# A change to a kernel

A Trainium2 kernel in Tile for eight cores. Each change is traced through the code before it is run; then its result is given, and at the end why.

## The inputs

From the reference program:

~~~python
D_MODEL = 1024
BATCH = 1
SEQ = 256
DEPTH = 2
HEAD_DIM = 64
N_HEADS_A = D_MODEL // (2 * HEAD_DIM)
N_HEADS_B = D_MODEL // (2 * HEAD_DIM)
N_KV_B = max(1, N_HEADS_B // 4)
GROUP_B = N_HEADS_B // N_KV_B
MIX_WIDTH = (N_HEADS_A + N_HEADS_B) * HEAD_DIM
DILATED_CONFIGS = ((128, 1), (512, 4), (2048, 16))
SWA_RADIUS = 128
N_BUCKETS = 32
MAX_DISTANCE = 1024
D_FF = ((8 * D_MODEL // 3 + 127) // 128) * 128
PLE_DIM = 256
EPS = 1e-6
QBLOCK = 128
NEG = -1e30
QKV_WIDTHS = (N_HEADS_A * HEAD_DIM, N_HEADS_A * HEAD_DIM, N_HEADS_A * HEAD_DIM,
              N_HEADS_B * HEAD_DIM, N_KV_B * HEAD_DIM, N_KV_B * HEAD_DIM)
QKV_WIDTH = sum(QKV_WIDTHS)
kernel_name = "hybrid_dilated_swa_macaron_encoder"
_drawn_inputs = setup_float32
def setup_float32(seed: int = 0) -> dict:
    key = jax.random.key(0)
    ks = jax.random.split(key, 20)
    f32 = jnp.float32
    def nrm(k, shape):
        return jax.random.normal(k, shape, f32)
    def w(k, shape, fan_in):
        return nrm(k, shape) * fan_in ** -0.5
    def gain(k, shape):
        return 1.0 + 0.05 * nrm(k, shape)
    return {
        "x": nrm(ks[0], (BATCH, SEQ, D_MODEL)),
        "p": nrm(ks[1], (DEPTH, BATCH, SEQ, PLE_DIM)),
        "rel_bias": 0.5 * nrm(ks[2], (N_BUCKETS, N_HEADS_A + N_HEADS_B)),
        "norm_ffn1": gain(ks[3], (DEPTH, D_MODEL)),
        "ffn1_w_in": w(ks[4], (DEPTH, D_MODEL, 2 * D_FF), D_MODEL),
        "ffn1_w_out": w(ks[5], (DEPTH, D_FF, D_MODEL), D_FF),
        "norm_mix": gain(ks[6], (DEPTH, D_MODEL)),
        "w_qkv": w(ks[7], (DEPTH, D_MODEL, QKV_WIDTH), D_MODEL),
        "q_norm_a": gain(ks[8], (DEPTH, HEAD_DIM)),
        "k_norm_a": gain(ks[9], (DEPTH, HEAD_DIM)),
        "q_norm_b": gain(ks[10], (DEPTH, HEAD_DIM)),
        "k_norm_b": gain(ks[11], (DEPTH, HEAD_DIM)),
        "sink_b": 0.5 * nrm(ks[12], (DEPTH, N_HEADS_B)),
        "w_o": w(ks[13], (DEPTH, MIX_WIDTH, D_MODEL), MIX_WIDTH),
        "norm_ffn2": gain(ks[14], (DEPTH, D_MODEL)),
        "ffn2_w_in": w(ks[15], (DEPTH, D_MODEL, 2 * D_FF), D_MODEL),
        "ffn2_w_out": w(ks[16], (DEPTH, D_FF, D_MODEL), D_FF),
        "norm_ple": gain(ks[17], (DEPTH, D_MODEL)),
        "w_ple_gate": w(ks[18], (DEPTH, D_MODEL, D_MODEL), D_MODEL),
        "w_ple_proj": w(ks[19], (DEPTH, PLE_DIM, D_MODEL), PLE_DIM),
    }
def setup_float32(seed=0):
    import zlib
    import numpy as np
    out = dict(_drawn_inputs(seed))
    spreads = {}
    factors = {'norm_mix': 3.77,
     'q_norm_a': 8.0,
     'k_norm_a': 8.0,
     'q_norm_b': 8.0,
     'k_norm_b': 8.0,
     'sink_b': 8.0,
     'norm_ple': 4.935}
    for name, (base, spread) in spreads.items():
        noise = np.random.default_rng([zlib.crc32(name.encode()), seed]).standard_normal(out[name].shape)
        drawn = base * np.exp(spread * noise) if base else spread * noise
        out[name] = __import__('jax').numpy.asarray(drawn.astype(out[name].dtype))
    for name, factor in factors.items():
        out[name] = (out[name] * factor).astype(out[name].dtype)
    return out
def setup_inputs():
    return {k: jnp.asarray(v).astype(jnp.bfloat16) for k, v in setup_float32(0).items()}
~~~

## The kernel

This version passes the check below. Lines that stand in the diff are not repeated here, as marked.

~~~python
import math
import numpy as np
import concourse.bass as bass
import concourse.tile as tile
from concourse import mybir
F = mybir.ActivationFunctionType
A = mybir.AluOpType
AX = mybir.AxisListType
BF = mybir.dt.bfloat16
F32 = mybir.dt.float32
F16 = mybir.dt.float16
I32 = mybir.dt.int32
U16 = mybir.dt.uint16
# ... lines 14 to 20 stand in the diff
def input_shard_spec():
    return {
        "ffn1_w_out": (None, ALL, None),
        "ffn2_w_out": (None, ALL, None),
        "w_o": (None, None, ALL),
        "w_ple_gate": (None, None, ALL),
        "w_ple_proj": (None, None, ALL),
    }
def _buckets():
    rel = np.arange(512) - 255
    n = np.abs(rel)
    nf = np.maximum(n, 1).astype(np.float32)
    large = 8 + (np.log(nf / np.float32(8)) / np.float32(math.log(128.0)) * np.float32(8)).astype(np.int32)
    large = np.minimum(large, 15)
    b = np.where(rel > 0, 16, 0) + np.where(n < 8, n, large)
    one = np.zeros((32, 512), np.float32)
    one[b, np.arange(512)] = 1.0
    return one
def _masks():
    i = np.arange(256)[:, None]
    j = np.arange(256)[None, :]
    d = np.abs(i - j)
    n = (d <= 64).astype(np.int32) + ((i - j) % 4 == 0) + ((i - j) % 16 == 0)
    a = np.where(n > 0, np.log(np.maximum(n, 1).astype(np.float64)), NEG)
    b = np.where(d <= 128, 0.0, NEG)
# ... lines 46 to 56 stand in the diff
        tp = es.enter_context(tc.sbuf_pool(name="temps", bufs=2))
        ps_gu = es.enter_context(tc.psum_pool(name="ps_gu", bufs=3))
# ... lines 59 to 124 stand in the diff
            kv = spid // 4
# ... lines 126 to 180 stand in the diff
        V.tensor_copy(gains[:], gps[:])
# ... lines 182 to 209 stand in the diff
            return st
        def half_rstd(st):
# ... lines 212 to 229 stand in the diff
            th = tp.tile([P, FF], F32, name="th")
# ... lines 231 to 238 stand in the diff
                T.transpose(tps[0:n, k, :], act[:, k * P : k * P + n], ident16[:])
            actT = tp.tile([P, 3, P], F16, name="actT")
            S.copy(actT[:, 0:2, :], tps[:, 0:2, :])
            V.tensor_copy(actT[0:96, 2, :], tps[0:96, 2, :])
            part = tp.tile([P, 8, P], F16, name="part")
            for q in range(2):
                fo = ps_fo.tile([P, 4, P], F32, name="fo", tag="fo")
                for m in range(4):
                    c = (4 * q + m) * P
                    for k in range(3):
                        n = min(P, FF - k * P)
                        T.matmul(
# ... lines 251 to 330 stand in the diff
            V.tensor_scalar(kT[:, h, :], tps[:, 1, :], kgf[:, l : l + 1], None, op0=A.mult)
# ... lines 332 to 364 stand in the diff
                for a in range(2):
                    T.transpose(tps[:, kt, a, :], p[:, a, kt * P : (kt + 1) * P], ident16[:])
            S.copy(pT[:, 0], tps[:, 0])
            V.tensor_copy(pT[:, 1], tps[:, 1])
# ... lines 369 to 401 stand in the diff
                V.tensor_copy(snkf[:, l : l + 1], snk[:, bass.ds(vpid + 8 * l, 1)])
            scr = nc.dram_tensor("bias_scratch", [2, P, 512], BF)
            for a in range(2):
                tab = tp.tile([32, P], BF, name="tab")
                V.tensor_copy(tab[:], rel[:, bass.ds(vpid + 8 * a, 1)].broadcast_to([32, P]))
                gp = ps_gu.tile([P, 512], F32, name="gp", tag="gu")
# ... lines 408 to 480 stand in the diff
~~~

## The check

Each version is built for the chip and then run in the instruction-level simulator with its race detector on. The run must end, and the outputs must be finite and agree with the reference within bounds. A version can fail by a data race, a semaphore race, a deadlock, NaN or inf, wrong values, a read of memory that it has not written, or a refusal by the build. The simulator fills memory that was never written with NaN and refuses most reads of bytes that still belong to an earlier tile. Tile gives a tile its slot at its first write; tiles of one tag take their slots in the order in which the code first writes them, while other ready work may be reordered; a deadlock over slots is found when the kernel is built. The race detector takes semaphore waits and drains, with what follows from them, as order. Queue order serves between TensorE's matmuls and transposes, except in the row-tile case below; on another engine it does not order a compute instruction's write after an earlier compute instruction's read, whatever the distance. It also counts as data races, when nothing orders them, two engines on one PSUM bank and 32-partition quadrant, reads included; two matmuls from different row tiles of one tiling mode into one bank and quadrant; and two Pool instructions in which different Q7 cores both read or both write the same 16 partitions, the cores being counted from each operand's start partition. A wait on an engine's compute instruction covers its earlier compute instructions. Most reads of SBUF or PSUM bytes last written under another tensor's name are refused, padding included.

## Change 1, to the kernel above

~~~diff
--- before.py
+++ after.py
@@ -14,7 +14,7 @@
 P = 128
 EPS = 1e-6
 NEG = -1e30
-XW = 264
+LW = 136
 FF = 352
 GROUPS = [list(range(8))]
 ALL = ("core_a", "core_b", "hbm")
@@ -46,11 +46,13 @@
     m = np.stack([a, b], axis=1).astype(np.float32)
     return np.ascontiguousarray(m.reshape(2, 128, 2, 256).transpose(1, 0, 2, 3))
 def kernel(tc, ins, outs):
+    import contextlib
+    import ml_dtypes
     nc = tc.nc
     V, S, T, G, SP = nc.vector, nc.scalar, nc.tensor, nc.gpsimd, nc.sync
     spid = SP.partition_id()
     vpid = V.partition_id()
-    import contextlib
+    bf16 = ml_dtypes.bfloat16
     with contextlib.ExitStack() as es:
         cp = es.enter_context(tc.sbuf_pool(name="const", bufs=1))
         wp = es.enter_context(tc.sbuf_pool(name="weights", bufs=1))
@@ -59,66 +61,55 @@
         ps_fo = es.enter_context(tc.psum_pool(name="ps_fo", bufs=2))
         ps_tr = es.enter_context(tc.psum_pool(name="ps_tr", bufs=1))
         ps_sm = es.enter_context(tc.psum_pool(name="ps_sm", bufs=2))
-        every = []
+        KINDS = ["a1", "hi", "lo", "ao", "x2", "a2", "xp", "xo"]
+        every = {}
         for l in range(2):
-            for st in range(7):
-                wide = st == 1
-                dt = U16 if wide else BF if (l == 1 and st == 6) else F16
+            for kd in KINDS:
+                dt = {"hi": BF, "lo": U16}.get(kd, F16)
+                if l == 1 and kd == "xo":
+                    dt = BF
                 for h in range(2):
-                    every.append(cp.tile([P, 8, XW if wide else P], dt, name=f"every{l}{st}{h}"))
+                    every[l, kd, h] = cp.tile([P, 8, LW if kd == "lo" else P], dt, name=f"every_{kd}{l}{h}")
+        slots = {key: i for i, key in enumerate(every)}
         cc = es.enter_context(
-            tc.collective(replica_groups=GROUPS, shared_outs=[e[:] for e in every], sems=28)
+            tc.collective(replica_groups=GROUPS, shared_outs=[e[:] for e in every.values()], sems=len(every))
         )
-        count = [0]
-        def gather(msg):
-            i = count[0]
-            count[0] += 1
-            inc = cc.remote_dma_broadcast_einops(
-                every[i][:], msg[:], remote_sem=cc.sems[i], repeat="R p f -> S p R f"
-            )
-            cc.wait_inc(cc.sems[i], inc, acquire=[every[i][:]])
-            return every[i]
-        def alltoall(src):
-            i = count[0]
-            count[0] += 1
-            inc = cc.remote_dma_broadcast_einops(
-                every[i][:], src[:], remote_sem=cc.sems[i], rearrange="R p S f -> S p R f"
-            )
-            cc.wait_inc(cc.sems[i], inc, acquire=[every[i][:]])
-            return every[i]
-        xr = cp.tile([P, 2, 1024], BF, name="xr")
-        for h in range(2):
-            SP.dma_start(out=xr[:, h, :], in_=ins["x"][0, h * P : (h + 1) * P, :])
-        nrm = cp.tile([64, P], BF, name="nrm")
-        for n, key in enumerate(["norm_ffn1", "norm_mix", "norm_ffn2", "norm_ple"]):
-            S.dma_start(
-                out=nrm[16 * n : 16 * (n + 1), :], in_=ins[key][:, :].rearrange("l (k p) -> (l k) p", p=P)
-            )
-        rel = cp.tile([32, 16], BF, name="rel")
-        S.dma_start(out=rel[:], in_=ins["rel_bias"][:, :])
-        import ml_dtypes
-        onehot_d = nc.inline_tensor(_buckets().astype(ml_dtypes.bfloat16), name="onehot_const")
-        mask_d = nc.inline_tensor(_masks(), name="mask_const")
-        ident_d = nc.inline_tensor(np.eye(128, dtype=np.float32).astype(ml_dtypes.bfloat16), name="ident_const")
-        identf_d = nc.inline_tensor(np.eye(128, dtype=np.float32), name="identf_const")
-        ident = cp.tile([P, P], BF, name="ident")
-        S.dma_start(out=ident[:], in_=ident_d[:, :])
+        def exchange(key, src, **pattern):
+            dst, sem = every[key], cc.sems[slots[key]]
+            inc = cc.remote_dma_broadcast_einops(dst[:], src[:], remote_sem=sem, **pattern)
+            cc.wait_inc(sem, inc, acquire=[dst[:]])
+            return dst
+        def gather(l, kd, h, msg):
+            return exchange((l, kd, h), msg, repeat="R p f -> S p R f")
+        def alltoall(l, kd, h, src):
+            return exchange((l, kd, h), src, rearrange="R p S f -> S p R f")
+        es.enter_context(tc.manual_schedule())
+        pending = []
+        SYNC = mybir.DependencyInfo(mybir.DependencyClass.Sync, mybir.DependencyReason.DATA)
+        def later(out, src):
+            pending.append((out, src))
+        def pace(n, after=None):
+            for _ in range(min(n, len(pending))):
+                out, src = pending.pop(0)
+                d = SP.dma_start(out=out, in_=src)
+                if after is not None:
+                    tc.add_manual_dep(d.ins, after.ins.name, SYNC, reason="pace the loads")
         W = {}
         def load_in(l, f):
             w = W["in", l, f] = wp.tile([P, 8, 2 * FF], BF, name=f"win{l}{f}", tag="win", bufs=3)
             src = ins[f"ffn{f}_w_in"][l].rearrange("(k p) c -> p k c", p=P)
             for k in range(0, 8, 2):
                 for g in range(2):
-                    SP.dma_start(
-                        out=w[:, k : k + 2, g * FF : (g + 1) * FF],
-                        in_=src[:, k : k + 2, bass.ds(spid * FF + g * 2816, FF)],
+                    later(
+                        w[:, k : k + 2, g * FF : (g + 1) * FF],
+                        src[:, k : k + 2, bass.ds(spid * FF + g * 2816, FF)],
                     )
         def load_out(l, f):
             w = W["out", l, f] = wp.tile([P, 3, 1024], BF, name=f"wout{l}{f}", tag="wout", bufs=3)
             src = ins[f"ffn{f}_w_out"][l]
             for k in range(3):
                 n = min(P, FF - k * P)
-                SP.dma_start(out=w[0:n, k, :], in_=src[k * P : k * P + n, :])
+                later(w[0:n, k, :], src[k * P : k * P + n, :])
         def load_qkv(l):
             w = W["qkv", l] = wp.tile([P, 8, 384], BF, name=f"wqkv{l}")
             src = ins["w_qkv"][l].rearrange("(k p) c -> p k c", p=P)
@@ -126,55 +117,81 @@
             for j, at in enumerate(
                 [spid * 64, spid * 64 + 1536, spid * 64 + 512, kv * 64 + 2048, spid * 64 + 1024, kv * 64 + 2176]
             ):
-                SP.dma_start(out=w[:, :, j * 64 : (j + 1) * 64], in_=src[:, :, bass.ds(at, 64)])
+                later(w[:, :, j * 64 : (j + 1) * 64], src[:, :, bass.ds(at, 64)])
         def load_o(l):
             w = W["o", l] = wp.tile([P, 8, P], BF, name=f"wo{l}")
             for a in range(2):
-                SP.dma_start(
-                    out=w[64 * a : 64 * (a + 1), :, :],
-                    in_=ins["w_o"][l, 512 * a : 512 * (a + 1)].rearrange("(k p) c -> p k c", p=64),
+                later(
+                    w[64 * a : 64 * (a + 1), :, :],
+                    ins["w_o"][l, 512 * a : 512 * (a + 1)].rearrange("(k p) c -> p k c", p=64),
                 )
-        def load_ple(l):
+        def load_gate(l):
             w = W["gate", l] = wp.tile([P, 8, P], BF, name=f"wgate{l}")
-            SP.dma_start(out=w[:], in_=ins["w_ple_gate"][l].rearrange("(k p) c -> p k c", p=P))
-        load_in(0, 1)
-        load_out(0, 1)
+            src = ins["w_ple_gate"][l].rearrange("(k p) c -> p k c", p=P)
+            for k in range(0, 8, 4):
+                later(w[:, k : k + 4, :], src[:, k : k + 4, :])
+        def load_pp(l):
+            later(pr[:, l], ins["p"][l, 0].rearrange("(t p) c -> p t c", p=P))
+            later(wproj[:, l], ins["w_ple_proj"][l].rearrange("(k p) c -> p k c", p=P))
+        onehot_d = nc.inline_tensor(_buckets().astype(bf16), name="onehot_const")
+        mask_d = nc.inline_tensor(_masks(), name="mask_const")
+        ident_d = nc.inline_tensor(np.eye(128, dtype=np.float32).astype(bf16), name="ident_const")
+        identf_d = nc.inline_tensor(np.eye(128, dtype=np.float32), name="identf_const")
+        ident = cp.tile([P, P], BF, name="ident")
+        nrm = cp.tile([64, P], BF, name="nrm")
+        rel = cp.tile([32, 16], BF, name="rel")
         onehot = cp.tile([32, 512], BF, name="onehot")
-        S.dma_start(out=onehot[:], in_=onehot_d[:, :])
         qg = cp.tile([P, 2], BF, name="qg")
         kg = cp.tile([P, 2], BF, name="kg")
+        snk = cp.tile([P, 16], BF, name="snk")
+        identf = cp.tile([P, P], F32, name="identf")
+        pr = cp.tile([P, 2, 2, 256], BF, name="pr")
+        wproj = cp.tile([P, 2, 2, P], BF, name="wproj")
+        bias = cp.tile([P, 2, 2, 256], F32, name="bias")
+        S.dma_start(out=ident[:], in_=ident_d[:, :])
+        for n, key in enumerate(["norm_ffn1", "norm_mix", "norm_ffn2", "norm_ple"]):
+            S.dma_start(
+                out=nrm[16 * n : 16 * (n + 1), :], in_=ins[key][:, :].rearrange("l (k p) -> (l k) p", p=P)
+            )
+        xr = cp.tile([P, 2, 1024], BF, name="xr")
+        SP.dma_start(out=xr[:, 0, :], in_=ins["x"][0, 0:P, :])
+        load_in(0, 1)
+        pace(2)
+        SP.dma_start(out=xr[:, 1, :], in_=ins["x"][0, P : 2 * P, :])
+        load_out(0, 1)
+        load_qkv(0)
+        pace(len(pending))
+        S.dma_start(out=rel[:], in_=ins["rel_bias"][:, :])
+        S.dma_start(out=onehot[:], in_=onehot_d[:, :])
+        S.dma_start(out=identf[:], in_=identf_d[:, :])
         for t, nm in ((qg, "q_norm"), (kg, "k_norm")):
             for a, s in enumerate("ab"):
                 S.dma_start(out=t[64 * a : 64 * (a + 1), :], in_=ins[f"{nm}_{s}"][:, :].rearrange("l e -> e l"))
-        snk = cp.tile([P, 16], BF, name="snk")
         S.dma_start(out=snk[:], in_=ins["sink_b"][:, :].flatten().unsqueeze(0).broadcast_to([P, 16]))
-        load_qkv(0)
+        for t in range(2):
+            later(bias[:, t], mask_d[:, t])
         load_o(0)
-        mask = cp.tile([P, 2, 2, 256], F32, name="mask")
-        S.dma_start(out=mask[:], in_=mask_d[:, :, :, :])
-        identf = cp.tile([P, P], F32, name="identf")
-        S.dma_start(out=identf[:], in_=identf_d[:, :])
         load_in(0, 2)
         load_out(0, 2)
-        load_ple(0)
-        pr = cp.tile([P, 2, 2, 256], BF, name="pr")
-        wproj = cp.tile([P, 2, 2, P], BF, name="wproj")
-        for l in range(2):
-            SP.dma_start(out=pr[:, l], in_=ins["p"][l, 0].rearrange("(t p) c -> p t c", p=P))
-            SP.dma_start(out=wproj[:, l], in_=ins["w_ple_proj"][l].rearrange("(k p) c -> p k c", p=P))
+        load_gate(0)
+        load_pp(0)
         load_in(1, 1)
         load_out(1, 1)
         load_qkv(1)
         load_o(1)
         load_in(1, 2)
         load_out(1, 2)
-        load_ple(1)
+        load_gate(1)
+        load_pp(1)
         ones = cp.tile([P, 1], BF, name="ones")
         V.memset(ones[:], 1.0)
+        mhalf = cp.tile([P, 4], F32, name="mhalf")
+        V.memset(mhalf[:], -0.5)
+        qT = cp.tile([P, 2, 2, P], F32, name="qT")
+        V.memset(qT[:], 0.0)
+        kT = cp.tile([P, 2, P], F32, name="kT")
         ident16 = cp.tile([P, P], F16, name="ident16")
         V.tensor_copy(ident16[:], ident[:])
-        mhalf = cp.tile([P, 1], F32, name="mhalf")
-        V.memset(mhalf[:], -0.5)
         gps = ps_tr.tile([P, 64], BF, name="gps", tag="tr")
         T.transpose(gps[:], nrm[:], ident[0:64, 0:64])
         gains = cp.tile([P, 64], F32, name="gains")
@@ -182,28 +199,25 @@
         mygain = cp.tile([P, 2], F32, name="mygain")
         for l in range(2):
             V.tensor_copy(mygain[:, l : l + 1], gains[:, bass.ds(vpid + 16 + 8 * l, 1)])
-        def prescale(w, n, l):
-            for k in range(8):
+        def prescale(w, n, l, ks=range(8)):
+            for k in ks:
                 c = 16 * n + 8 * l + k
                 V.tensor_scalar(w[:, k, :].bitcast(F16), w[:, k, :], gains[:, c : c + 1], None, op0=A.mult)
         resid = [tp.tile([P, P], F32, name="resid", bufs=4) for h in range(2)]
-        xT = []
-        for h in range(2):
-            t = cp.tile([P, 8, P], BF, name=f"xT{h}")
+        xT = [cp.tile([P, 8, P], BF, name=f"xT{h}") for h in range(2)]
+        def load_x(h):
             for q in range(2):
-                xps = ps_gu.tile([P, 4, P], BF, name="xps", tag="gu")
+                xps = ps_fo.tile([P, 4, P], BF, name="xps", tag="fo")
                 for k in range(4):
                     c = 4 * q + k
                     T.transpose(xps[:, k, :], xr[:, h, c * P : (c + 1) * P], ident[:])
-                if q == 0:
-                    S.copy(t[:, 0:4, :], xps[:])
-                else:
-                    V.tensor_copy(t[:, 4:8, :], xps[:])
-            V.tensor_copy(resid[h][:], t[:, bass.ds(vpid, 1), :].squeeze(1))
-            xT.append(t)
-        def mean_square(xT):
+                S.copy(xT[h][:, 4 * q : 4 * q + 4, :], xps[:])
+            V.tensor_copy(resid[h][:], xT[h][:, bass.ds(vpid, 1), :].squeeze(1))
+        def squares(xT):
             sq = tp.tile([P, 8, P], BF, name="sq")
             V.tensor_tensor(sq[:], xT[:], xT[:], op=A.mult)
+            return sq
+        def row_sums(sq):
             st = ps_sm.tile([P, 1], F32, name="st", tag="sm")
             for k in range(8):
                 T.matmul(st[:], lhsT=sq[:, k, :], rhs=ones[:], start=(k == 0), stop=(k == 7))
@@ -212,18 +226,21 @@
             v4 = tp.tile([P, 1], F32, name="v4")
             V.tensor_scalar(v4[:], st[:], 4.0 / 1024, 4 * EPS, op0=A.mult, op1=A.add)
             rh = tp.tile([P, 1], F32, name="rh")
-            G.tensor_tensor(rh[:], v4[:], mhalf[:], op=A.pow)
+            G.tensor_tensor(rh[:], v4[:], mhalf[:, 0:1], op=A.pow)
             return v4, rh
-        def ffn_partial(l, f, xT):
-            w, wo = W["in", l, f], W["out", l, f]
-            st = mean_square(xT)
+        def ffn_in(l, f, xT):
+            w = W["in", l, f]
+            sq = squares(xT)
             g = ps_gu.tile([P, FF], F32, name="g", tag="gu")
             u = ps_gu.tile([P, FF], F32, name="u", tag="gu")
-            for c, o in ((0, g), (1, u)):
+            def mm(c, o):
                 for k in range(8):
                     T.matmul(
-                        o[:], lhsT=xT[:, k, :], rhs=w[:, k, c * FF : (c + 1) * FF].bitcast(F16), start=(k == 0), stop=(k == 7)
+                        o[:], lhsT=xT[:, k, :], rhs=w[:, k, c * FF : (c + 1) * FF].bitcast(F16),
+                        start=(k == 0), stop=(k == 7),
                     )
+            mm(0, g)
+            st = row_sums(sq)
             v4, rh = half_rstd(st)
             rq = tp.tile([P, 1], F32, name="rq")
             V.reciprocal(rq[:], v4[:])
@@ -231,8 +248,12 @@
             S.activation(th[:], g[:], F.Tanh, scale=rh[:])
             a = tp.tile([P, FF], F32, name="a")
             V.scalar_tensor_tensor(a[:], th[:], 1.0, g[:], op0=A.add, op1=A.mult)
+            mm(1, u)
             act = tp.tile([P, FF], F16, name="act")
             V.scalar_tensor_tensor(act[:], a[:], rq[:], u[:], op0=A.mult, op1=A.mult)
+            return act
+        def ffn_out(l, f, act):
+            wo = W["out", l, f]
             tps = ps_tr.tile([P, 3, P], F16, name="tps", tag="tr")
             for k in range(3):
                 n = min(P, FF - k * P)
@@ -251,80 +272,78 @@
                             fo[:, m, :], lhsT=wo[0:n, k, c : c + P], rhs=actT[0:n, k, :], start=(k == 0), stop=(k == 2)
                         )
                 if q == 0:
-                    V.tensor_copy(part[:, 0:4, :], fo[:])
+                    S.copy(part[:, 0:4, :], fo[:])
                 else:
-                    S.copy(part[:, 4:8, :], fo[:])
-            return part
-        def update(h, delta, name):
-            msg = cp.tile([P, P], F16, name=f"msg_{name}{h}")
-            V.tensor_tensor(msg[:], delta[:], resid[h][:], op=A.add)
-            new = tp.tile([P, P], F32, name="resid", bufs=4)
-            V.tensor_tensor(new[:], delta[:], resid[h][:], op=A.add)
-            resid[h] = new
-            return msg
-        def update_wide(h, delta, l):
-            new = tp.tile([P, P], F32, name="resid", bufs=4)
-            V.tensor_tensor(new[:], delta[:], resid[h][:], op=A.add)
-            resid[h] = new
-            msg = cp.tile([P, XW], U16, name=f"msg_mix{l}{h}")
-            sq = tp.tile([P, P], BF, name="sqo", bufs=1)
-            S.activation(sq[:], new[:], F.Square)
-            y = tp.tile([P, P], F32, name="y")
-            V.tensor_scalar(y[:], new[:], mygain[:, l : l + 1], None, op0=A.mult)
-            V.tensor_copy(msg[:, 0:P].bitcast(BF), y[:])
-            V.tensor_tensor(msg[:, P : 2 * P].bitcast(BF), y[:], msg[:, 0:P].bitcast(BF), op=A.subtract)
-            st = ps_sm.tile([P, 1], F32, name="sto", tag="sm")
-            T.matmul(st[:], lhsT=sq[:], rhs=ones[:], start=True, stop=True)
-            nc.any.memset(msg[:, 258:XW], 0)
-            S.copy(msg[:, 256:258].bitcast(F32), st[:])
-            return msg
+                    S.copy(part[:, 4:6, :], fo[:, 0:2, :])
+                    last = V.tensor_copy(part[:, 6:8, :], fo[:, 2:4, :])
+            return part, last
         def summed(parts):
             s = ps_sm.tile([P, P], F32, name="s", tag="sm")
             for r in range(8):
                 T.matmul(s[:], lhsT=ident16[:], rhs=parts[:, r, :], start=(r == 0), stop=(r == 7))
             return s
-        def rsqrt(v, n):
-            y = tp.tile([P, n], F32, name="rs_y")
-            sh = tp.tile([P, n], I32, name="rs_sh")
-            V.tensor_scalar(sh[:], v[:].bitcast(I32), 1, None, op0=A.arith_shift_right)
-            V.tensor_scalar(y[:].bitcast(I32), sh[:], -1.0, float(0x5F3759DF), op0=A.mult, op1=A.add)
-            for i in range(2):
-                b = tp.tile([P, n], F32, name=f"rs_b{i}")
-                V.tensor_tensor(b[:], y[:], y[:], op=A.mult)
-                V.scalar_tensor_tensor(b[:], b[:], -0.5, v[:], op0=A.mult, op1=A.mult)
-                y2 = tp.tile([P, n], F32, name=f"rs_y{i}")
-                V.scalar_tensor_tensor(y2[:], b[:], 1.5, y[:], op0=A.add, op1=A.mult)
-                y = y2
-            return y
-        def qkv(l, h, xT, kT, qT, vv):
+        def new_resid(h, delta):
+            new = tp.tile([P, P], F32, name="resid", bufs=4)
+            V.tensor_tensor(new[:], delta[:], resid[h][:], op=A.add)
+            resid[h] = new
+            return new
+        def update(l, kd, h, delta, n=3):
+            msg = tp.tile([P, P], F16, name="msg", bufs=4)
+            last = V.tensor_tensor(msg[:], delta[:], resid[h][:], op=A.add)
+            out = gather(l, kd, h, msg)
+            new_resid(h, delta)
+            pace(n, last)
+            return out
+        def update_mix(l, h, delta, n=3):
+            new = new_resid(h, delta)
+            g = mygain[:, l : l + 1]
+            sq = tp.tile([P, P], BF, name="sqo")
+            S.activation(sq[:], new[:], F.Square)
+            hi = tp.tile([P, P], BF, name="hi")
+            V.tensor_scalar(hi[:], new[:], g, None, op0=A.mult)
+            xh = gather(l, "hi", h, hi)
+            lo = tp.tile([P, LW], U16, name="lo")
+            nc.vector.memset(lo[:, P + 2 : LW], 0)
+            V.scalar_tensor_tensor(lo[:, 0:P].bitcast(BF), new[:], g, hi[:], op0=A.mult, op1=A.subtract)
+            st = ps_sm.tile([P, 1], F32, name="sto", tag="sm")
+            T.matmul(st[:], lhsT=sq[:], rhs=ones[:], start=True, stop=True)
+            last = S.copy(lo[:, P : P + 2].bitcast(F32), st[:])
+            xl = gather(l, "lo", h, lo)
+            pace(n, last)
+            return xh, xl
+        def qkv_in(l, h, xh, xl):
             w = W["qkv", l]
             o = ps_gu.tile([P, 384], F32, name="o", tag="gu")
-            for k in range(8):
-                for j in range(2):
-                    T.matmul(
-                        o[:], lhsT=xT[:, k, j * P : (j + 1) * P].bitcast(BF), rhs=w[:, k, :],
-                        start=(k == 0 and j == 0), stop=(k == 7 and j == 1),
-                    )
+            for j, x in enumerate((xh, xl)):
+                for k in range(8):
+                    lhsT = x[:, k, 0:P] if j == 0 else x[:, k, 0:P].bitcast(BF)
+                    T.matmul(o[:], lhsT=lhsT, rhs=w[:, k, :], start=(k == 0 and j == 0), stop=(k == 7 and j == 1))
             st = tp.tile([P, 1], F32, name="stm")
-            V.tensor_reduce(st[:], xT[:, :, 256:258].bitcast(F32).rearrange("p r o -> p o r"), axis=AX.X, op=A.add)
-            v5 = tp.tile([P, 5], F32, name="v5")
-            V.tensor_scalar(v5[:, 4:5], st[:], 1.0 / 1024, EPS, op0=A.mult, op1=A.add)
+            V.tensor_reduce(st[:], xl[:, :, P : P + 2].bitcast(F32).rearrange("p r o -> p o r"), axis=AX.X, op=A.add)
+            vx = tp.tile([P, 1], F32, name="vx")
+            V.tensor_scalar(vx[:], st[:], 1.0 / 1024, EPS, op0=A.mult, op1=A.add)
             ve = tp.tile([P, 1], F32, name="ve")
-            V.tensor_scalar(ve[:], v5[:, 4:5], EPS, None, op0=A.mult)
+            V.tensor_scalar(ve[:], vx[:], EPS, None, op0=A.mult)
+            rx = tp.tile([P, 1], F32, name="rx")
+            G.tensor_tensor(rx[:], vx[:], mhalf[:, 0:1], op=A.pow)
             sq4 = tp.tile([P, 4, 64], F32, name="sq4")
             S.activation(sq4[:], o[:, 0:256], F.Square)
             ss = tp.tile([P, 4], F32, name="ss")
             V.tensor_reduce(ss[:], sq4[:], axis=AX.X, op=A.add)
-            V.tensor_scalar(v5[:, 0:4], ss[:], 1.0 / 64, ve[:], op0=A.mult, op1=A.add)
-            rs = rsqrt(v5, 5)
+            v5 = tp.tile([P, 4], F32, name="v5")
+            V.tensor_scalar(v5[:], ss[:], 1.0 / 64, ve[:], op0=A.mult, op1=A.add)
+            rs = tp.tile([P, 4], F32, name="rs")
+            G.tensor_tensor(rs[:], v5[:], mhalf[:], op=A.pow)
+            S.activation(vv[:, h, :], o[:, 256:384], F.Copy, scale=rx[:])
             qk = tp.tile([P, 4, 64], F32, name="qk")
             V.tensor_tensor(
                 qk[:],
                 o[:, 0:256].rearrange("p (a e) -> p a e", a=4),
-                rs[:, 0:4].unsqueeze(2).broadcast_to([P, 4, 64]),
+                rs[:].unsqueeze(2).broadcast_to([P, 4, 64]),
                 op=A.mult,
             )
-            S.activation(vv[:, h, :], o[:, 256:384], F.Copy, scale=rs[:, 4:5])
+            return qk
+        def qk_transpose(l, h, qk):
             tps = ps_tr.tile([P, 2, P], F32, name="qkt", tag="tr")
             for j in range(2):
                 T.transpose(tps[:, j, :], qk[:, 2 * j : 2 * j + 2, :], identf[:])
@@ -332,33 +351,38 @@
             for a in range(2):
                 r = slice(64 * a, 64 * (a + 1))
                 S.activation(qT[r, h, a, :], tps[r, 0, :], F.Copy, scale=qgf[r, l : l + 1])
-        def attend(l, h, kT, qT, vv):
+        def scores(h):
             s = ps_gu.tile([P, 2, 256], F32, name="s", tag="gu")
             for a in range(2):
                 T.matmul(s[:, a, :], lhsT=qT[:, h, a, :], rhs=kT[:], start=True, stop=True)
+            return s
+        def softmax(l, h, s):
             lg = tp.tile([P, 2, 256], F32, name="lg")
             m = tp.tile([P, 2], F32, name="m")
+            nm = tp.tile([P, 2], F32, name="nm")
+            p = tp.tile([P, 2, 256], F16, name="p")
+            den = tp.tile([P, 2], F32, name="den")
             for a in range(2):
                 V.tensor_tensor_reduce(
                     out=lg[:, a, :], in0=s[:, a, :], in1=bias[:, h, a, :], scale=1.0, scalar=NEG,
                     op0=A.add, op1=A.max, accum_out=m[:, a : a + 1],
                 )
-            nm = tp.tile([P, 2], F32, name="nm")
             V.tensor_scalar(nm[:, 0:1], m[:, 0:1], -1.0, None, op0=A.mult)
             V.tensor_scalar(nm[:, 1:2], m[:, 1:2], snkf[:, l : l + 1], -1.0, op0=A.max, op1=A.mult)
-            p = tp.tile([P, 2, 256], F16, name="p")
-            den = tp.tile([P, 2], F32, name="den")
             for a in range(2):
                 S.activation(
                     p[:, a, :], lg[:, a, :], F.Exp, bias=nm[:, a : a + 1], accum_out=den[:, a : a + 1]
                 )
             es_ = tp.tile([P, 1], F32, name="es")
             S.activation(es_[:], nm[:, 1:2], F.Exp, bias=snkf[:, l : l + 1])
+            return p, den, es_
+        def normalize(p, den, es_):
             V.tensor_tensor(den[:, 1:2], den[:, 1:2], es_[:], op=A.add)
             rd = tp.tile([P, 2], F32, name="rd")
             V.reciprocal(rd[:], den[:])
             for a in range(2):
                 V.tensor_scalar(p[:, a, :], p[:, a, :], rd[:, a : a + 1], None, op0=A.mult)
+        def attend(l, h, p):
             tps = ps_tr.tile([P, 2, 2, P], F16, name="pt", tag="tr")
             pT = tp.tile([P, 2, 2, P], F16, name="pT")
             for kt in range(2):
@@ -369,33 +393,35 @@
             o = ps_sm.tile([P, 2, P], F32, name="oT", tag="sm")
             for kt in range(2):
                 T.matmul(o[:], lhsT=vv[:, kt, :], rhs=pT[:, kt], start=(kt == 0), stop=(kt == 1))
-            msg = cp.tile([P, P], F16, name=f"msg_ao{l}{h}")
-            V.tensor_copy(msg[0:64, :], o[0:64, 0, :])
+            msg = tp.tile([P, P], F16, name="msg", bufs=4)
             S.copy(msg[64:128, :], o[64:128, 1, :])
-            return msg
-        def proj(l, h, oT):
+            last = V.tensor_copy(msg[0:64, :], o[0:64, 0, :])
+            out = gather(l, "ao", h, msg)
+            pace(3, last)
+            return out
+        def proj(l, oT):
             w = W["o", l]
             s = ps_sm.tile([P, P], F32, name="wo", tag="sm")
             for r in range(8):
                 T.matmul(s[:], lhsT=w[:, r, :], rhs=oT[:, r, :], start=(r == 0), stop=(r == 7))
-            return update(h, s, f"o{l}")
-        def ple_delta(l, h, xT):
+            return s
+        def ple_gate(l, xT):
             w = W["gate", l]
-            st = mean_square(xT)
-            v4, rh = half_rstd(st)
+            sq = squares(xT)
+            st = row_sums(sq)
             gt = ps_sm.tile([P, P], F32, name="gt", tag="sm")
             for k in range(8):
                 T.matmul(gt[:], lhsT=xT[:, k, :], rhs=w[:, k, :].bitcast(F16), start=(k == 0), stop=(k == 7))
+            v4, rh = half_rstd(st)
             th = tp.tile([P, P], F32, name="pth")
             S.activation(th[:], gt[:], F.Tanh, scale=rh[:])
-            return th, pph[l][h]
-        prescale(W["in", 0, 1], 0, 0)
-        bias = mask
+            return th
         qgf = cp.tile([P, 2], F32, name="qgf")
         kgf = cp.tile([P, 2], F32, name="kgf")
         snkf = cp.tile([P, 2], F32, name="snkf")
         pph = [[cp.tile([P, P], F32, name=f"pph{l}{h}") for h in range(2)] for l in range(2)]
-        def make_bias():
+        tbs = []
+        def make_tables():
             V.tensor_scalar(qgf[:], qg[:], 0.125, None, op0=A.mult)
             V.tensor_copy(kgf[:], kg[:])
             for l in range(2):
@@ -408,73 +434,94 @@
                 T.matmul(gp[:], lhsT=tab[:], rhs=onehot[:], start=True, stop=True)
                 gs = tp.tile([P, 512], BF, name="gs")
                 S.copy(gs[:], gp[:])
-                S.dma_start(out=scr[a], in_=gs[:])
+                SP.dma_start(out=scr[a], in_=gs[:])
+            for a in range(2):
                 tb = tp.tile([P, 2, 256], BF, name="tb")
                 for t in range(2):
                     src = scr[a]
                     skew = bass.AP(src.tensor, a * P * 512 + 255 - 128 * t, [[511, P], [1, 256]])
-                    S.dma_start(out=tb[:, t, :], in_=skew)
-                V.tensor_tensor(bias[:, :, a, :], tb[:], mask[:, :, a, :], op=A.add)
-        def make_pp():
-            for l in range(2):
-                pT = tp.tile([P, 2, 256], BF, name="plT", bufs=1)
-                tps = ps_tr.tile([P, 2, 256], BF, name="ptp", tag="tr")
+                    SP.dma_start(out=tb[:, t, :], in_=skew)
+                tbs.append(tb)
+        def make_bias():
+            for a in range(2):
+                V.tensor_tensor(bias[:, :, a, :], bias[:, :, a, :], tbs[a][:], op=A.add)
+        def make_pp(l):
+            pT = tp.tile([P, 2, 256], BF, name="plT", bufs=1)
+            tps = ps_tr.tile([P, 2, 256], BF, name="ptp", tag="tr")
+            for k in range(2):
+                for t in range(2):
+                    T.transpose(tps[:, k, t * P : (t + 1) * P], pr[:, l, t, k * P : (k + 1) * P], ident[:])
+            S.copy(pT[:], tps[:])
+            for t in range(2):
+                o = ps_sm.tile([P, P], F32, name="ppo", tag="sm")
                 for k in range(2):
-                    for t in range(2):
-                        T.transpose(tps[:, k, t * P : (t + 1) * P], pr[:, l, t, k * P : (k + 1) * P], ident[:])
-                S.copy(pT[:], tps[:])
-                for t in range(2):
-                    o = ps_sm.tile([P, P], F32, name="ppo", tag="sm")
-                    for k in range(2):
-                        T.matmul(
-                            o[:], lhsT=pT[:, k, t * P : (t + 1) * P], rhs=wproj[:, l, k, :], start=(k == 0), stop=(k == 1)
-                        )
-                    V.tensor_scalar(pph[l][t][:], o[:], 0.5, None, op0=A.mult)
+                    T.matmul(
+                        o[:], lhsT=pT[:, k, t * P : (t + 1) * P], rhs=wproj[:, l, k, :], start=(k == 0), stop=(k == 1)
+                    )
+                V.tensor_scalar(pph[l][t][:], o[:], 0.5, None, op0=A.mult)
+        H = range(2)
+        load_x(0)
+        load_x(1)
+        make_tables()
+        prescale(W["in", 0, 1], 0, 0)
         cur = xT
         for l in range(2):
-            kT = cp.tile([P, 2, P], F32, name=f"kT{l}", tag="kT")
-            qT = cp.tile([P, 2, 2, P], F32, name=f"qT{l}", tag="qT")
-            vv = cp.tile([P, 2, P], F16, name=f"vv{l}", tag="vv")
-            G.memset(qT[:], 0.0)
-            parts = [None, None]
-            for h in range(2):
-                parts[h] = alltoall(ffn_partial(l, 1, cur[h]))
+            vv = cp.tile([P, 2, P], F16, name=f"vv{l}")
+            acts = [ffn_in(l, 1, cur[h]) for h in H]
+            parts = []
+            for h in H:
+                part, last = ffn_out(l, 1, acts[h])
+                parts.append(alltoall(l, "a1", h, part))
+                pace(3, last)
             if l == 0:
                 make_bias()
-            nxt = [gather(update_wide(h, summed(parts[h]), l)) for h in range(2)]
-            for h in range(2):
-                qkv(l, h, nxt[h], kT, qT, vv)
-            oT = [gather(attend(l, h, kT, qT, vv)) for h in range(2)]
+            xs = [update_mix(l, h, summed(parts[h])) for h in H]
+            qk = [qkv_in(l, h, *xs[h]) for h in H]
+            for h in H:
+                qk_transpose(l, h, qk[h])
+            sc = [scores(h) for h in H]
+            sm = [softmax(l, h, sc[h]) for h in H]
+            oT = []
+            for h in H:
+                normalize(*sm[h])
+                oT.append(attend(l, h, sm[h][0]))
             prescale(W["in", l, 2], 2, l)
-            nxt = [gather(proj(l, h, oT[h])) for h in range(2)]
-            for h in range(2):
-                parts[h] = alltoall(ffn_partial(l, 2, nxt[h]))
+            cur = [update(l, "x2", h, proj(l, oT[h])) for h in H]
+            acts = [ffn_in(l, 2, cur[h]) for h in H]
+            parts = []
+            for h in H:
+                part, last = ffn_out(l, 2, acts[h])
+                parts.append(alltoall(l, "a2", h, part))
+                pace(3, last)
             prescale(W["gate", l], 3, l)
-            if l == 0:
-                make_pp()
-            nxt = [gather(update(h, summed(parts[h]), f"f2{l}")) for h in range(2)]
+            make_pp(l)
+            cur = [update(l, "xp", h, summed(parts[h])) for h in H]
             if l == 0:
                 prescale(W["in", 1, 1], 0, 1)
+                ths = [ple_gate(l, cur[h]) for h in H]
                 cur = []
-                for h in range(2):
-                    th, pp = ple_delta(l, h, nxt[h])
+                for h in H:
                     dl = tp.tile([P, P], F16, name="dl")
-                    V.scalar_tensor_tensor(dl[:], th[:], 1.0, pp[:], op0=A.add, op1=A.mult)
+                    V.scalar_tensor_tensor(dl[:], ths[h][:], 1.0, pph[l][h][:], op0=A.add, op1=A.mult)
                     dT = ps_sm.tile([P, P], F32, name="dT", tag="sm")
                     T.matmul(dT[:], lhsT=dl[:], rhs=ident16[:], start=True, stop=True)
-                    cur.append(gather(update(h, dT, f"p{l}")))
+                    cur.append(update(l, "xo", h, dT))
             else:
-                for h in range(2):
-                    xrow = ps_sm.tile([P, P], F32, name="xrow", tag="sm")
+                base = []
+                for h in H:
+                    xrow = ps_tr.tile([P, P], F32, name="xrow", tag="tr")
                     T.transpose(xrow[:], resid[h][:], identf[:])
-                    base = tp.tile([P, P], F32, name="base")
-                    V.tensor_tensor(base[:], xrow[:], pph[l][h][:], op=A.add)
-                    th, pp = ple_delta(l, h, nxt[h])
+                    b = tp.tile([P, P], F32, name="base")
+                    V.tensor_tensor(b[:], xrow[:], pph[l][h][:], op=A.add)
+                    base.append(b)
+                ths = [ple_gate(l, cur[h]) for h in H]
+                for h in H:
                     dl = tp.tile([P, P], F32, name="dlf")
-                    V.tensor_tensor(dl[:], th[:], pp[:], op=A.mult)
-                    msg = cp.tile([P, P], BF, name=f"msg_out{h}")
-                    V.tensor_tensor(msg[:], dl[:], base[:], op=A.add)
-                    full = gather(msg)
+                    V.tensor_tensor(dl[:], ths[h][:], pph[l][h][:], op=A.mult)
+                    msg = tp.tile([P, P], BF, name="msgo")
+                    V.tensor_tensor(msg[:], dl[:], base[h][:], op=A.add)
+                    full = gather(l, "xo", h, msg)
                     SP.dma_start(
                         out=outs[0][0, h * P : (h + 1) * P, :], in_=full[:].rearrange("p r f -> p (r f)")
                     )
+        pace(len(pending))
~~~

### Trace

1. The diff in order.
- `XW = 264` becomes `LW = 136`.
- `every` becomes a dict over 8 kinds, 2 layers and 2 halves: 32 buffers and `sems=len(every)` semaphores, up from 28.
- `exchange` replaces the counter, and `tc.manual_schedule()` is entered.
- Weight loads go through `later`/`pace` with manual dependencies.
- Small loads are reordered. `qT`, `kT` become single tiles, and `mhalf` is [P,4].
- `xps` moves to tag `fo`.
- `mean_square`, `ffn_partial`, `qkv`, `attend` and `ple_delta` are split. `update_wide` becomes `update_mix`, sending `hi` and `lo`.
- `rsqrt` gives way to Pool `pow`.
- `bias` receives the mask by DMA, and table DMAs move to SP.
- `make_pp` runs per layer, and the main loop runs stage by stage over both halves.

2. Receive buffers. Each `(l, kd, h)` key is used by how many calls? Per layer and half: a1, hi, lo, ao, x2, a2, xp, xo, one exchange each. `slots[key]` gives 0..31, so every semaphore and buffer is used once. No second arrival can meet an old wait. Bytes per (l,h): 7·2048 + 8·136·2 = 16512. Before it was 6·2048 + 8·264·2 = 16512, so this space is unchanged, and the many `msg_*` const tiles go away.

3. Are all bytes of `lo` written before the send? Columns 0:128 come from `scalar_tensor_tensor`. Columns 128:130 come from `S.copy(lo[:, P : P + 2].bitcast(F32), st[:])`, at byte 256, a multiple of 4. Columns 130:136 come from `nc.vector.memset(lo[:, P + 2 : LW], 0)`. All 136 are covered. On receipt the row step is 272 bytes, 68 fp32 words, so `xl[:, :, P : P + 2].bitcast(F32)` stays aligned.

4. Values of the split: `hi = bf16(new*g)` and `lo = new*g - hi`, as the removed pair of ops gave. `qkv_in` sums 16 matmuls into `o`, with `start` at j=0,k=0 and `stop` at j=1,k=7. `every[..,"hi",..]` is BF, and `lo` is bitcast to BF. Same sum in another order.

5. Pacing: is each weight written before its reader in program order? Immediate: win01 (8), wout01 (3), qkv0 (6). Pending, numbered: bias 1-2, o0 3-4, in02 5-12, out02 13-15, gate0 16-17, pr0 18, wproj0 19, in11 20-27, out11 28-30, qkv1 31-36, o1 37-38, in12 39-46, out12 47-49, gate1 50-51, pr1/wproj1 52-53.
Issued totals: after a1 6, update_mix 12, ao 18, x2 24, a2 30, xp 36, xo 42, layer-1 a1 48, then 51 and 53.
Readers: `make_bias` at 6 needs 2. `prescale(in02)` at 18 needs 12. `proj` at 18 needs 4. `ffn_out(0,2)` at 24 needs 15. `make_pp(0)` at 30 needs 19. `prescale(in11)` at 36 needs 27. `ffn_out(1,1)` at 42 needs 30. Layer-1 `qkv_in` at 53 needs 36. `prescale(gate0)` at 30 needs 17, and the later layer-1 readers follow at 53. No reader precedes its load.

6. Can a load wait for a slot that never frees? `win` has 3 slots. in12 is the fourth and first issued as item 39, in xo of layer 0. It takes in01's slot, whose last reader is `mm(1, u)` for h=1, much earlier in the code. `wout12` at item 47 takes wout01's slot, also long finished. The manual edge runs from the DMA `d.ins` to `after`, an instruction issued before it. No cycle.

7. PSUM slots under code order. Banks: 3+2+1+2 = 8. `gu` order: g0, u0, g1, u1. u1 needs g0's slot, and g0's readers `th` and `a` of h=0 were issued before. `scores` keeps s0, s1 while three slots exist and o0, o1 have been read. `ple_gate` keeps `st` and `gt` in the two `sm` slots. Both are read inside the same call, before h=1 asks. `xrow` uses `tr` and is read by the next add. `xps` in `fo` is copied at once.

8. SBUF temps with two buffers: acts, qk, p, den, es, pth, tb, base all have exactly two live tiles. In layer 1 each of them that asks again does so only after the earlier pair's last reader. `resid` with 4 holds two current plus a new one. `msg` with 4 is reused by code order ao0, ao1, x2 0, x2 1, xp 0; the fifth waits for ao0's send. `part` is likewise reused after its send in the earlier code, with Tile recording the send as reader. No request blocks on a later instruction.

9. Two engines on one bank: `S.copy(part[:, 4:6, :], fo[:, 0:2, :])` and `V.tensor_copy(part[:, 6:8, :], fo[:, 2:4, :])` read one bank. The Trainium skill says reads against reads collide there. Tile's bank tracker orders any same-bank pair of two engines within a tensor, so a wait separates them. The same closes `tps` in `qk_transpose`.

10. Shared `qT`. Zeros come once from `V.memset`. Each layer writes only rows r of slot a, that is 0:64 for a=0 and 64:128 for a=1, so the other halves stay zero in layer 1. Layer-1 overwrites of `qT`/`kT` follow layer-0 `scores`, and Tile tracks the write-after-read. `kT` gets both halves before `scores`.

11. Pool `pow`. Operands are SBUF fp32: `vx`, `v5`, `mhalf[:]` [P,4], start partition 0, so each Q7 core keeps its own 16 partitions. `vx = st/1024 + EPS` and `v5 = ss/64 + EPS*vx` are positive, so no NaN arises. `rx` and `rs` replace the old column 4 and columns 0:4.

12. Bias. DMA puts `mask_d[:, t]` into `bias[:, t]`, then `make_bias` adds `tbs[a]` in place, once, at l=0. The skew's largest element is 255 + 511·127 + 255 = 65407 < 65536. The scratch write and the skewed read are both on SP. The Trainium skill gives DMAs no order by queue, so this needs the dependence on `scr`, which Tile tracks through the tensor that `skew` names.

13. Collective deadlock. Every core issues the same order, each send before its own wait. A straight walk of the code satisfies each wait, so manual order on every engine has no cycle. The printed lines do not show which engine holds `wait_inc`; no placement breaks this walk.

14. The tail: at l=1, `resid[h]` after xp is transposed, `pph` added, then `th*pph` added: x + 0.5(1+tanh)·pp. `msgo` is BF, matching `xo` of layer 1.

15. No fault found. The riskiest new access is the paced load of in12 into in01's slot, closed by the issue count 39 falling after `ffn_in(0,1)` for both halves. What remains open is the builder's treatment of manual order and 32 semaphores, which nothing printed contradicts. The forecast is a pass.

Verdict before the run: it passes the check (chance of passing: 81 in 100).

### Result

The version passed the check.

## Why change 1 passed

A near version read memory that it had not written, or went out of bounds:

~~~text
concourse.bass_interp.WorkerFailure: Worker process crashed during simulation: 3 (exit code 1), 4 (exit code 1), 5 (exit code 1), 6 (exit code 1), 8 (exit code 1)
Worker 3 raised RuntimeError: Attempt to read data for sbuf tensor win11_207 (id: 57) accessed memory that's partially uninitialized
(The other workers' errors are in this exception's `raised`, and on stderr.)
~~~

From that version to this one:

~~~diff
--- before.py
+++ after.py
@@ -288,5 +288,5 @@
             resid[h] = new
             return new
-        def update(l, kd, h, delta, n=2):
+        def update(l, kd, h, delta, n=3):
             msg = tp.tile([P, P], F16, name="msg", bufs=4)
             last = V.tensor_tensor(msg[:], delta[:], resid[h][:], op=A.add)
@@ -295,5 +295,5 @@
             pace(n, last)
             return out
-        def update_mix(l, h, delta, n=2):
+        def update_mix(l, h, delta, n=3):
             new = new_resid(h, delta)
             g = mygain[:, l : l + 1]
@@ -398,5 +398,5 @@
             last = V.tensor_copy(msg[0:64, :], o[0:64, 0, :])
             out = gather(l, "ao", h, msg)
-            pace(2, last)
+            pace(3, last)
             return out
         def proj(l, oT):
@@ -473,5 +473,5 @@
                 part, last = ffn_out(l, 1, acts[h])
                 parts.append(alltoall(l, "a1", h, part))
-                pace(2, last)
+                pace(3, last)
             if l == 0:
                 make_bias()
@@ -493,5 +493,5 @@
                 part, last = ffn_out(l, 2, acts[h])
                 parts.append(alltoall(l, "a2", h, part))
-                pace(2, last)
+                pace(3, last)
             prescale(W["gate", l], 3, l)
             make_pp(l)
~~~

The place that could most easily have broken is the paced loading. A load exists in program order only once `pace` pops it from `pending`, so any reader placed before that pop reads bytes that the load has not written. This rule comes from the code and the message.

The queue before `prescale(W["in", 1, 1], 0, 1)` holds 2 bias loads, 2 for `load_o(0)`, 8 for `load_in(0, 2)`, 3 for `load_out(0, 2)`, 2 for `load_gate(0)` and 2 for `load_pp(0)`. That makes `win11` items 20 to 27.

Twelve calls precede that prescale: a1, mix, ao, x2, a2 and xp, two halves each. With `pace(3, last)` and `n=3` they issue 36 items, so all 27 are out.

The near version used 2, so only 24 were out. Items 20 to 24 fill k 0 to 3 and the first half of k 4 and 5. `prescale` at k=4 would then read `w[:, k, :]` with its second half unwritten. The message says just that of `win11_207`: "partially uninitialized".

At 2 per call the earlier readers still hold: `prescale(W["in", l, 2], 2, l)` needs 12 and has exactly 12, and `make_pp(0)` needs 19 and has 20.

On a chip. No chip run of this version is shown, and a pass in the simulator leaves that open.

The trace in hindsight. The forecast was right. Step 5 decided it: its item numbers and totals recount correctly, and "`prescale(in11)` at 36 needs 27" is the margin that the near version lacked. Step 15 is false in "The riskiest new access is the paced load of in12 into in01's slot": the riskiest is the read of `win11`, 36 issued against 27 needed, and 24 at two per call. Step 13 wrongly supposes that some engine holds the wait, in "The printed lines do not show which engine holds `wait_inc`". By default the call executes nothing and holds no engine; this core's later accesses to the buffer in `acquire=` wait. The pass settles, for the checker, the open doubts on manual order, 32 semaphores and the dependence on `scr`.

To carry over. Where a change issues loads from a queue a few at a time, number the queue and compare the issued total with the items needed at each reader, including prescaling passes that read weights early.
